# A change to a kernel

A Trainium2 kernel in raw Bass. Each change is traced through the code before it is run; then its result is given, and at the end why.

## The inputs

From the reference program:

~~~python
D_MODEL = 1024
BATCH = 1
SEQ = 512
DEPTH = 2
CTX_LEN = 256
GRID_W = 64
N_MOD = 9
D_FF = 2816
POOL_WINDOWS = (2, 4, 8, 16)
POOL_GROUP = 64
POOL_WIDTH = POOL_GROUP * len(POOL_WINDOWS)
MLA_HEADS = 4
MLA_NOPE = 64
MLA_ROPE = 32
MLA_V = 64
MLA_Q_RANK = 384
MLA_KV_RANK = 256
MLA_WIDTH = MLA_HEADS * MLA_V
DIFF_HEADS = 4
DIFF_DIM = 64
DIFF_V = 2 * DIFF_DIM
DIFF_WIDTH = DIFF_HEADS * DIFF_V
MIX_WIDTH = POOL_WIDTH + MLA_WIDTH + DIFF_WIDTH
IN_POOL = POOL_WIDTH
IN_MLA = MLA_Q_RANK + MLA_KV_RANK + MLA_ROPE
IN_DIFF = 3 * DIFF_HEADS * 2 * DIFF_DIM
IN_WIDTH = IN_POOL + IN_MLA + IN_DIFF
ROPE_BASE = 10000.0
Q_BLOCK = 128
EPS = 1e-6
kernel_name = "hymba_pool_mla_diff_macaron"
F32 = jnp.float32
_drawn_inputs = setup_inputs
def setup_inputs(seed: int = 0) -> dict:
    key = jax.random.key(seed)
    ks = iter(jax.random.split(key, 32))
    def nrm(shape, scale):
        return jax.random.normal(next(ks), shape, F32) * scale
    def gain(shape):
        return 1.0 + nrm(shape, 0.02)
    L = DEPTH
    return {
        "x": nrm((BATCH, SEQ, D_MODEL), 1.0),
        "c": nrm((BATCH, D_MODEL), 1.0),
        "ctx": nrm((BATCH, CTX_LEN, D_MODEL), 1.0),
        "c_ctx": nrm((D_MODEL,), 1.0),
        "w_mod": nrm((L, D_MODEL, N_MOD * D_MODEL), 0.5 * D_MODEL ** -0.5),
        "b_mod": nrm((L, N_MOD * D_MODEL), 0.01),
        "ffn1_norm": gain((L, D_MODEL)),
        "ffn1_w1": nrm((L, D_MODEL, D_FF), D_MODEL ** -0.5),
        "ffn1_w3": nrm((L, D_MODEL, D_FF), D_MODEL ** -0.5),
        "ffn1_w2": nrm((L, D_FF, D_MODEL), D_FF ** -0.5),
        "mix_norm": gain((L, D_MODEL)),
        "w_in": nrm((L, D_MODEL, IN_WIDTH), D_MODEL ** -0.5),
        "w_out": nrm((L, MIX_WIDTH, D_MODEL), MIX_WIDTH ** -0.5),
        "pool_w": nrm((L, len(POOL_WINDOWS), POOL_GROUP, POOL_GROUP), POOL_GROUP ** -0.5),
        "pool_scale": 1.0 + nrm((L, POOL_WIDTH), 0.1),
        "mla_q_norm": gain((L, MLA_Q_RANK)),
        "mla_w_uq": nrm((L, MLA_Q_RANK, MLA_HEADS * (MLA_NOPE + MLA_ROPE)), MLA_Q_RANK ** -0.5),
        "mla_kv_norm": gain((L, MLA_KV_RANK)),
        "mla_w_ukv": nrm((L, MLA_KV_RANK, MLA_HEADS * (MLA_NOPE + MLA_V)), MLA_KV_RANK ** -0.5),
        "diff_lambda": nrm((L, 4, DIFF_DIM), 0.1),
        "diff_subln": gain((L, DIFF_V)),
        "ffn2_norm": gain((L, D_MODEL)),
        "ffn2_w1": nrm((L, D_MODEL, D_FF), D_MODEL ** -0.5),
        "ffn2_w3": nrm((L, D_MODEL, D_FF), D_MODEL ** -0.5),
        "ffn2_w2": nrm((L, D_FF, D_MODEL), D_FF ** -0.5),
        "final_norm": gain((D_MODEL,)),
    }
def setup_inputs(seed=0):
    import zlib
    import numpy as np
    out = dict(_drawn_inputs(seed))
    spreads = {}
    factors = {'b_mod': 3.601,
     'ffn1_norm': 8.0,
     'mix_norm': 8.0,
     'pool_scale': 2.881,
     'mla_q_norm': 8.0,
     'mla_w_uq': 3.284,
     'mla_kv_norm': 8.0,
     'diff_lambda': 8.0,
     'diff_subln': 42.873,
     'ffn2_norm': 8.0,
     'final_norm': 7.956}
    for name, (base, spread) in spreads.items():
        noise = np.random.default_rng([zlib.crc32(name.encode()), seed]).standard_normal(out[name].shape)
        drawn = base * np.exp(spread * noise) if base else spread * noise
        out[name] = __import__('jax').numpy.asarray(drawn.astype(out[name].dtype))
    for name, factor in factors.items():
        out[name] = (out[name] * factor).astype(out[name].dtype)
    return out
~~~

## The kernel

This version passes the check below. Parts that the changes do not touch are left out, as marked.

~~~python
import math
from contextlib import ExitStack
import numpy as np
import concourse.bass as bass
from concourse import mybir
P = 128
D, SEQ, CTX, DEPTH = 1024, 512, 256, 2
TOK = SEQ + CTX
BLK = 512
TAIL = 320
SHIFT_AT = TOK
GRID_W = 64
# ... lines 13 to 15 left out
KD = D // P
# ... lines 17 to 23 left out
DDIM = 64
# ... lines 25 to 31 left out
UNITS_MOD = N_MOD * KD
PRO_UNITS = 2 * KD
MOD_T = 2
MOD_W = MOD_T * P
MOD_CUT = 6
LAG = 4
# ... lines 38 to 40 left out
SC_DIFF = DDIM ** -0.5
LAM_INIT = [0.8 - 0.6 * math.exp(-0.3 * i) for i in range(DEPTH)]
G_FFN1, G_MIX, G_FFN2, G_POOL, G_QN, G_KVN, G_SUB, G_LAYER = 0, 8, 16, 24, 26, 29, 31, 32
G_FINAL = DEPTH * G_LAYER
G_ROWS = G_FINAL + KD
# ... lines 46 to 49 left out
AX = mybir.AxisListType
def plan_sweeps():
    sweeps, base = [], 0
    def add(layer, what, n, kt, ctx, arg=0):
        nonlocal base
        sweeps.append(dict(layer=layer, what=what, n=n, kt=kt, ctx=ctx, arg=arg, base=base))
        base += n
    for i in range(DEPTH):
        more = i < DEPTH - 1
        for ffn in ("ffn1", "ffn2"):
            both = (ffn == "ffn1" or more,) * 2
            for g in range(GROUPS):
                add(i, ffn + "_up", FG, KD, both, g)
                add(i, ffn + "_down", KD // 2, FG, both, g)
            if ffn == "ffn1":
                add(i, "in", 2, KD, (more, more), 0)
                add(i, "in", 1, KD, (more, True), 4)
                add(i, "in", 1, KD, (True, True), 6)
                add(i, "in", 2, KD, (more, more), 8)
                add(i, "in", 4, KD, (True, True), 12)
                add(i, "out", KD // 2, KD, (more, more))
    for w in sweeps:
        w["to"] = next((v for v in sweeps if v["base"] > w["base"] and starts_norm(v)), None) if ends_step(w) else None
    return sweeps
def mod_tile(w):
    if w["layer"] == 0 and w["what"].startswith("ffn"):
        return PRO_UNITS + MOD_T * sum(v["n"] for v in plan_sweeps() if v["base"] < w["base"] and v["layer"] == 0
                                       and v["what"].startswith("ffn"))
    if w["layer"] == 1 and w["what"] == "ffn1_down" and w["arg"] == 0:
        return DEPTH * UNITS_MOD - MOD_T * w["n"]
    return None
# ... lines 81 to 100 left out
    return sum(1 for task in TASKS[:count] if task[2] == who)
# ... lines 102 to 106 left out
N_IN = sum(w["n"] for w in plan_sweeps() if w["layer"] == 0 and w["what"] == "in")
def units_before(w, what):
# ... lines 109 to 115 stand in the diff
N_COUNTS = ROWS + GRID_W + CTX
def build(nc, t, out):
    SWEEPS = plan_sweeps()
    with ExitStack() as stack:
        def sb(name, cols, dt=F32, parts=P):
            return stack.enter_context(nc.sbuf_tensor(name, [parts, cols], dt))
        def sem(name):
            return stack.enter_context(nc.semaphore(name))
        def overlay(*specs):
            with ExitStack() as s:
                return [s.enter_context(nc.sbuf_tensor(n, [P, c], dt)) for n, c, dt in specs]
# ... lines 127 to 130 left out
        ident = sb("ident", P)
        ones = sb("ones", P)
        fold = sb("fold", 32)
        mod = sb("mod", DEPTH * UNITS_MOD * 2)
        b_mod = sb("b_mod", DEPTH * UNITS_MOD)
        gains = sb("gains", G_ROWS)
        silu_c = sb("silu_c", KD * 2)
        scale_a = sb("scale_a", KD * 2)
        bias = [sb(f"bias{i}", 2) for i in range(2)]
        gate = sb("gate", KD * 2)
        neg_lam = sb("neg_lam", DEPTH)
        lam_sum = sb("lam_sum", 2 * DEPTH)
        lam_exp = sb("lam_exp", 2 * DEPTH)
        sub_gain = sb("sub_gain", DEPTH)
# ... lines 145 to 152 left out
        act_buf, hid_buf, sq = buf[0], buf[1], buf[2:4]
# ... lines 154 to 158 left out
        mod_w, mod_acc, *mod_part = overlay(("mod_w", KD * MOD_W, F32), ("mod_acc", 2 * MOD_W, F32),
                                            ("mod_part0", FG * 8 * MOD_T, F32), ("mod_part1", FG * 8 * MOD_T, F32))
# ... lines 161 to 167 stand in the diff
            ("pool_rows_lo", 2 * TOK, F32), ("cos_d", SEQ, F32), ("sin_d", SEQ, F32), ("perm_d", P, F32),
            ("perm_m", P, F32))
# ... lines 170 to 179 stand in the diff
        pair = [stack.enter_context(nc.psum_tensor(f"pair{i}", [P, 1024], F32)) for i in range(4)]
        raw_full = [sem(f"raw_full{s}") for s in range(2)]
# ... lines 182 to 184 left out
        pair_free = [sem(f"pair_free{s}") for s in range(2)]
        krope_full = sem("krope_full")
        c_full = sem("c_full")
# ... lines 188 to 199 stand in the diff
        xt_out = [sem("xt_out_act"), sem("xt_out_dve")]
        lam_ready = sem("lam_ready")
        fold_full = sem("fold_full")
# ... lines 203 to 205 left out
        mod_done = sem("mod_done")
        mod_out = sem("mod_out")
# ... lines 208 to 215 left out
        shift_ready = sem("shift_ready")
        nhi_ready = sem("nhi_ready")
        n_ready = sem("n_ready")
# ... lines 219 to 280 left out
        def norm_width(w):
            return TOK if w["what"] == "in" else width(w, 1)
        def is_krope(w, s):
            return w["what"] == "in" and w["arg"] == 6 and s == 1
        def width(w, s):
            return TOK if w["ctx"][s] else SEQ
        def tile(tensor, k, n=TOK, at=0):
            return tensor[:, bass.ds(k * TOK + at, n)]
# ... lines 289 to 299 stand in the diff
            L = w["layer"]
            chunk, gain = {"ffn1_up": (0, G_FFN1), "in": (3, G_MIX), "ffn2_up": (6, G_FFN2)}[w["what"]]
            return mod_col(L, chunk), L * G_LAYER + gain
# ... lines 303 to 324 left out
        def _(sp):
# ... lines 326 to 332 left out
            for a in range(TOK // P):
                src = t["x"][0][a * P:(a + 1) * P, :] if a < SEQ // P else t["ctx"][0][a * P - SEQ:(a + 1) * P - SEQ, :]
                sp.dma_start(x_tok[:, a * D:(a + 1) * D], src).then_inc(x_full, 16)
            for L in range(DEPTH):
                small(rows[0:UNITS_MOD, L * P:(L + 1) * P], as_rows(t["b_mod"][L]))
                for name, col in (("ffn1_norm", G_FFN1), ("mix_norm", G_MIX), ("ffn2_norm", G_FFN2),
# ... lines 339 to 341 left out
                    r0 = L * G_LAYER + col
                    small(rows[r0:r0 + v.shape[0], 2 * P:3 * P], v)
            small(rows[G_FINAL:G_ROWS, 2 * P:3 * P], as_rows(t["final_norm"]))
# ... lines 345 to 354 stand in the diff
                dst = raw_w[s][:, 0:w["kt"] * P].rearrange("p (k c) -> p k c", c=P)
# ... lines 356 to 360 left out
                else:
                    sp.dma_start(dst, cols(w, i, s)).then_inc(raw_full[s], 16)
            def load_mod(w, i, before, L):
                if w["layer"] == 0 and w["what"] == "ffn2_up" and w["arg"] == 0 and isinstance(i, int):
                    sp.wait_ge(pv_diff, N_STEPS[0])
                if not (isinstance(before, int) and before == 0):
                    sp.wait_ge(mod_sum, 2 * KD * before)
                src = t["w_mod"][L].rearrange("(k p) c -> p k c", p=P)
                sp.dma_start(mod_w[:, :].rearrange("p (k c) -> p k c", k=KD),
                             src[:, :, bass.ds((mod_tile(w) - L * UNITS_MOD + MOD_T * i) * P, MOD_W)]).then_inc(mod_full, 16)
            batches = 0
            for q, w in enumerate(SWEEPS):
                u0 = mod_tile(w)
# ... lines 374 to 379 stand in the diff
                for a, b in ((1, cut), (cut, w["n"])):
                    if a < b:
                        with sp.Fori(a, b) as i:
# ... lines 383 to 388 left out
                if w["what"] == "in" and w["arg"] == 0:
                    sp.dma_start(pool_inv, t["k_pool_inv"]).then_inc(counts_full, 16)
# ... lines 391 to 423 left out
        def _(pe):
            pe.wait_ge(c_full, 16 * 3)
            pe.transpose(pair[2][:, 0:2 * KD], c_rows[0:2 * KD, :], ident[0:2 * KD, 0:2 * KD]).then_inc(c_done, 1)
            for k in range(KD):
                if k == 0:
                    pe.wait_ge(x_full, 16 * (TOK // P))
                if k >= 2:
                    pe.wait_ge(xt_out[k % 2], k // 2)
# ... lines 432 to 437 left out
            for L in range(DEPTH):
                pe.transpose(pair[3][:, L * P:L * P + UNITS_MOD], rows[0:UNITS_MOD, L * P:(L + 1) * P],
                             ident[0:UNITS_MOD, 0:UNITS_MOD])
            pe.transpose(pair[3][:, 2 * P:2 * P + G_ROWS], rows[0:G_ROWS, 2 * P:3 * P], ident[0:G_ROWS, 0:G_ROWS])
# ... lines 442 to 460 stand in the diff
                    pe.wait_ge(std_ready, cnt["std"])
                pe.wait_ge(xsum_ready, KD * cnt["x"])
                for a, m in halves(w_cols):
                    pe.matmul(pair[3][:, a:a + m], ones[:, :], x_sum[:, a:a + m], start=True, stop=False)
                pe.wait_ge(xsq_ready, KD * cnt["x"])
                for a, m in halves(w_cols):
                    mm = pe.matmul(pair[3][:, a:a + m], ones[:, :], sq[1][:, a:a + m], start=False, stop=True)
                mm.then_inc(xsum_done, 1)
                cnt["std"] += 1
# ... lines 470 to 477 left out
            def values_mla(L, c):
# ... lines 479 to 487 left out
                for a in range(nk // P):
                    kt = k0 // P + a
# ... lines 490 to 504 left out
            def turn_diff(L, h, n):
# ... lines 506 to 508 left out
                elif h == 1:
                    pe.wait_ge(mla_out, sum(N_PIECES[:L + 1]))
                else:
                    pe.wait_ge(pt_mla, sum(N_STEPS[:L + 1]))
# ... lines 513 to 519 stand in the diff
                for wt, src in ((hi, src_hi), (hi, src_lo), (lo, src_hi)):
                    opens, closes = k == 0 and wt is hi and src is src_hi, k == w["kt"] - 1 and wt is lo
                    if down or w["what"] == "out":
                        for a, m in halves(width(w, s)):
# ... lines 524 to 533 stand in the diff
                if not (first and w["base"] == 0):
                    pe.wait_ge(pair_free[s], w["base"] + i)
            def norm_row(k):
                if k == 0:
                    pe.wait_ge(shift_ready, cnt["n"] // KD + 1)
                pe.wait_ge(n_ready, cnt["n"] + k + 1)
            def unit(w, i, s, first):
                open_slot(w, i, s, first)
                for k in range(w["kt"]):
                    if first and s == 0:
                        if w["what"].endswith("_down"):
                            pe.wait_ge(h_ready, cnt["h"] + k + 1)
# ... lines 546 to 551 stand in the diff
                    if n < KD:
                        norm_row(n)
                        row(w, n, 0)
                    if n == LAG:
                        if sums:
                            sum_stream(sums)
                        open_slot(w, 0, 1, True)
                    if n >= LAG:
                        row(w, n - LAG, 1)
# ... lines 561 to 592 left out
            def mod_fold(w):
                pe.wait_ge(fold_full, 16 * 4)
                pe.wait_ge(mod_folded, cnt["batch"])
                pe.wait_ge(mod_out, cnt["mod"])
                n = w["n"]
                for j in range(4):
                    mm = pe.matmul(pair[2][32 * j:32 * (j + 1), 0:2 * MOD_T * n], fold[:, :],
                                   mod_part[cnt["mod"] % 2][:, j:8 * MOD_T * n:4], start=True, stop=True)
                mm.then_inc(mod_done, 1)
                cnt["mod"] += 1
# ... lines 603 to 610 stand in the diff
                        sum_stream(norm_width(w))
                    if before is not None and mod_tile(before) is not None:
# ... lines 613 to 622 left out
            def mixer(L):
# ... lines 624 to 637 left out
                for a, (what, arg, _) in enumerate(TASKS):
# ... lines 639 to 653 left out
                    dst = task_start(a)
# ... lines 655 to 730 left out
                def values_diff(c):
# ... lines 732 to 739 left out
                    for a in range(nk // P):
                        kt = k0 // P + a
# ... lines 742 to 760 left out
            for q, w in enumerate(SWEEPS):
                if starts_norm(w):
# ... lines 763 to 773 stand in the diff
                if w["what"] == "in" and w["arg"] == 12 or w["what"].endswith("_up") and w["arg"] == 1:
                    cnt["n"] += KD
# ... lines 776 to 778 left out
            pe.wait_ge(n_ready, cnt["n"] + KD)
            for a in range(SEQ // P):
                if a < 2:
                    pe.wait_ge(pair_free[a], SWEEPS[-1]["base"] + SWEEPS[-1]["n"])
# ... lines 783 to 786 left out
                mm.then_inc(fin_done, 1)
        @block.scalar
# ... lines 789 to 800 stand in the diff
                if is_krope(w, s):
                    act.wait_ge(krope_full, 16 * (HEADS - 1) * (w["layer"] + 1))
                if not (first and w["base"] == 0):
                    act.wait_ge(unit_done[s], w["base"] + i)
                act.copy(hi_w[s][:, 0:w["kt"] * P], raw_w[s][:, 0:w["kt"] * P]).then_inc(hi_ready[s], 1)
# ... lines 806 to 815 left out
            def latent_rstd(L):
# ... lines 817 to 823 left out
                act.activation(rs_q[:, 0:m], rs_q[:, 0:m], ACT.Exp, scale=-0.5).then_inc(lat_rstd, 1)
            def square_x(i, s, w_cols):
                act.wait_ge(xsum_ready, KD * cnt["x"] + 2 * i + s)
                act.activation(sq[s][:, 0:w_cols], tile(x, 2 * i + s, w_cols), ACT.Square).then_inc(xsq_ready, 1)
            def std(src, w_cols, n):
# ... lines 829 to 831 left out
                act.wait_ge(log_ready, cnt["std"])
                act.activation(rstd[:, 0:w_cols], rstd[:, 0:w_cols], ACT.Exp, scale=-0.5).then_inc(std_ready, 1)
# ... lines 834 to 840 stand in the diff
                for e, a, m, of in blocks(w_cols):
                    ins = act.activation(n_hi[:, bass.ds(of(k), m)], tile(x, k, m, a), ACT.Identity,
                                         scale=scale_a[:, bass.ds(2 * k + e, 1)])
                ins.then_inc(nhi_ready, 1)
            def norm_x(w_cols, w):
                if w is not None:
                    if late_rows(w) and w["base"]:
                        before = [v for v in SWEEPS if v["layer"] == w["layer"] and v["what"] == "out"][0]
                        for s in range(2):
                            act.wait_ge(unit_done[s], before["base"] + before["n"])
# ... lines 851 to 854 left out
                        finish(before, before["n"] - 1, 1)
                        act.wait_ge(pair_free[0], before["base"] + before["n"])
# ... lines 857 to 874 stand in the diff
                if what.endswith("_up"):
                    if s == 0:
                        act.wait_ge(pair_free[0], n)
                        for e, (a, m) in parts:
                            ins = act.activation(act_buf[:, a:a + m], act_buf[:, a:a + m], ACT.Silu,
                                                 bias=bias[0][:, e:e + 1])
                        ins.then_inc(silu_done, 1)
                    else:
                        act.wait_ge(hid_ready, cnt["h"] + i + 1)
                        act.copy(tile(h_hi, i, width(w, 1)), hid_buf[:, 0:width(w, 1)]).then_inc(hhi_ready, 1)
# ... lines 885 to 932 left out
            def mixer(L):
# ... lines 934 to 938 left out
                for a, (what, arg, who) in enumerate(TASKS):
# ... lines 940 to 956 left out
                    else:
                        of, m = (mla_k, TOK) if what == "kn" else (mla_q, nq_all)
# ... lines 959 to 1017 left out
                act.activation(sub_sum[:, 0:n_steps], sub_sum[:, 0:n_steps], ACT.Exp, scale=-0.5).then_inc(sub_ready, 1)
                out_mla(n_steps - 1)
                high_mla(n_steps - 1)
                for h in range(HEADS):
# ... lines 1022 to 1028 stand in the diff
                        for k in range(KD):
                            act.wait_ge(xt_out[k % 2], k // 2 + 1)
                            square_x(k // 2, k % 2, TOK)
                        split_hi(w, 0, 0, True)
                    norm_x(norm_width(w), w)
                if w["what"] == "out":
                    mixer(w["layer"])
                sweep(q)
# ... lines 1037 to 1039 left out
            for a in range(0, SEQ // P):
                act.wait_ge(fin_done, a + 1)
                act.copy(x_tok[:, a * D:(a + 1) * D], pair[a % 2][:, :]).then_inc(fin_out, 1)
        @block.vector
        def _(dve):
            links = 0
            def link(ins):
                nonlocal links
                links += 1
                ins.then_inc(dve_chain, 1)
# ... lines 1050 to 1055 stand in the diff
                dve.tensor_copy(tile(x, k), pair[1][:, 0:TOK]).then_inc(xt_out[1], 1)
            dve.wait_ge(cols_done, 1)
# ... lines 1058 to 1076 stand in the diff
                m = w["kt"] * P
                dve.tensor_tensor(lo_w[s][:, 0:m], raw_w[s][:, 0:m], hi_w[s][:, 0:m].bitcast(F32), ALU.subtract)\
                   .then_inc(lo_ready[s], 1)
            def clear_x():
                dve.memset(x_sum[:, :], 0.0).then_inc(xsum_ready, 1)
            def add_x(i, s, w_cols):
                dve.wait_ge(xsq_ready, KD * cnt["x"] + 2 * i + s + 1)
                dve.wait_ge(xsum_ready, KD * cnt["x"] + 2 * i + s + 1)
                dve.tensor_tensor(x_sum[:, 0:w_cols], x_sum[:, 0:w_cols], sq[s][:, 0:w_cols], ALU.add)\
                   .then_inc(xsum_ready, 1)
            def wait_rstd():
                dve.wait_ge(std_ready, cnt["std"] + 1)
                cnt["std"] += 1
            def scales(w):
                shift, gain = norm_of(w)
                dve.wait_ge(mod_out, cnt["mod"])
                for e in range(2):
                    ins = dve.scalar_tensor_tensor(out=scale_a[:, e:16:2], in0=mod[:, shift + 16 + e:shift + 32:2], scalar=1.0,
                                                   in1=gains[:, gain:gain + KD], op0=ALU.add, op1=ALU.mult)
                ins.then_inc(scale_ready, 1)
                cnt["scale"] += 1
# ... lines 1098 to 1105 stand in the diff
                    ins = dve.scalar_tensor_tensor(out=n_lo[:, bass.ds(of(k), m)], in0=tile(x, k, m, a),
                                                   scalar=scale_a[:, bass.ds(2 * k + e, 1)],
                                                   in1=n_hi[:, bass.ds(of(k), m)].bitcast(F32),
                                                   op0=ALU.mult, op1=ALU.subtract)
# ... lines 1110 to 1126 stand in the diff
                    low(0, w_cols)
                    low(1, w_cols)
                split_lo(w, 0, 1)
                if late_rows(w):
# ... lines 1131 to 1133 left out
                    if mod_tile(w) is not None:
                        mod_add(w, 0, 0, KD)
# ... lines 1136 to 1142 stand in the diff
                    if s == 1 and not (isinstance(i, int) and cnt["h"] + i == 0):
# ... lines 1144 to 1150 stand in the diff
                        for e, (a, m) in enumerate(halves(m_all)):
                            ins = dve.scalar_tensor_tensor(out=hid_buf[:, a:a + m], in0=hid_buf[:, a:a + m],
# ... lines 1153 to 1155 left out
                elif what == "in":
                    before = units_before(w, "in") + i
                    dve.wait_ge(unit_done[s], n)
                    if not (isinstance(before, int) and before == 0):
# ... lines 1160 to 1169 stand in the diff
                    for e, (a, m) in enumerate(halves(m_all)):
                        xs = tile(x, 2 * i + s, m, a)
                        ins = dve.scalar_tensor_tensor(out=xs, in0=pair[s][:, a:a + m],
                                                       scalar=gate[:, bass.ds((2 * i + s) * 2 + e, 1)], in1=xs,
                                                       op0=ALU.mult, op1=ALU.add)
                    ins.then_inc(pair_free[s], 1)
# ... lines 1176 to 1185 left out
            def latent_apply(L):
                dve.wait_ge(lat_rstd, L + 1)
                for t0, nt, gain, m, r in ((T_KV, 2, G_KVN, TOK, rs_kv), (T_Q, 3, G_QN, TOK if L < DEPTH - 1 else SEQ, rs_q)):
                    for k in range(nt):
                        g = L * G_LAYER + gain + k
                        ins = dve.scalar_tensor_tensor(out=tile(proj, t0 + k, m), in0=tile(proj, t0 + k, m),
                                                       scalar=gains[:, g:g + 1], in1=r[:, 0:m], op0=ALU.mult, op1=ALU.mult)
                    ins.then_inc(applied, 1)
            def hid_low(w, i):
                m_all = width(w, 1)
# ... lines 1196 to 1198 left out
            def mod_add(w, i, k0, k1, ahead=0):
                b = cnt["batch"] + i
                if k0 == 0:
                    dve.wait_ge(mod_full, (b + 1) * 16)
                    if not (isinstance(b, int) and b == 0):
                        dve.wait_ge(mod_folded, b)
                for k in range(k0, k1):
                    for e in range(2):
                        acc, part = mod_acc[:, e * MOD_W:(e + 1) * MOD_W], mod_w[:, k * MOD_W:(k + 1) * MOD_W]
                        gain = silu_c[:, 2 * k + e:2 * k + e + 1]
                        if k == 0:
                            ins = dve.tensor_scalar(acc, part, gain, None, ALU.mult)
                        else:
                            dve.wait_ge(mod_sum, 2 * KD * b + 2 * k + e - 1)
                            ins = dve.scalar_tensor_tensor(out=acc, in0=part, scalar=gain, in1=acc,
                                                           op0=ALU.mult, op1=ALU.add)
                        ins.then_inc(mod_sum, 1)
                if k1 < KD:
                    return
                dve.wait_ge(mod_sum, 2 * KD * (b + 1))
                at = i * (8 * MOD_T)
                dve.tensor_reduce(mod_part[(cnt["mod"] + ahead) % 2][:, bass.ds(at, 8 * MOD_T)],
                                  mod_acc[:, :].rearrange("p (j f) -> p j f", f=32), AX.X, ALU.add,
                                  apply_transpose=True).then_inc(mod_folded, 1)
            def mod_evict(w):
# ... lines 1224 to 1228 left out
                bias = b_mod[:, u:u + MOD_T * n].rearrange("p (b m) -> p b m", m=MOD_T)
                for e in range(2):
                    ins = dve.tensor_tensor(cols_of[:, :, :, e], sums[:, :, e, :], bias, ALU.add)
# ... lines 1232 to 1293 left out
            def rotate(L, a, arg, nq_all):
# ... lines 1295 to 1300 left out
                ins = dve.tensor_tensor(src, buf[0][:, 0:SEQ], buf[1][:, 0:SEQ], ALU.add)
# ... lines 1302 to 1406 left out
        def _(pool):
            links = 0
            def link(ins):
                nonlocal links
                links += 1
                ins.then_inc(pool_chain, 1)
                pool.wait_ge(pool_chain, links)
            def window_sums(length, view, g):
                src, dst = pool_a, pool_b
                for level in range(1, 2 * g + 3):
                    parts = slice(64, P) if level == 2 * g + 2 else slice(0, P)
                    lo, hi = 1 << (level - 1), length - (0, 0, 1, 3, 8)[level]
# ... lines 1419 to 1421 left out
                    src, dst = dst, src
# ... lines 1423 to 1434 left out
            for L in range(DEPTH):
# ... lines 1436 to 1440 left out
                for g in range(2):
# ... lines 1442 to 1455 left out
                    ins = pool.tensor_tensor(tile(proj, g, SEQ), pool_c[:, :], tile(proj, g, SEQ), ALU.subtract)
                    if L < DEPTH - 1:
# ... lines 1458 to 1464 left out
                        ins = pool.tensor_tensor(tile(proj, g, CTX, SEQ), pool_c[:, 0:CTX], tile(proj, g, CTX, SEQ),
# ... lines 1466 to 1507 left out
~~~

## The check

Each version is built for the chip and then run in the instruction-level simulator with its race detector on. The run must end, and the outputs must be finite and agree with the reference within bounds. A version can fail by a data race, a semaphore race, a deadlock, NaN or inf, wrong values, a read of memory that it has not written, or a refusal by the build. The simulator fills memory that was never written with NaN and refuses most reads of bytes that still belong to an earlier tile. The race detector takes semaphore waits and drains, with what follows from them, as order. Queue order serves between TensorE's matmuls and transposes, except in the row-tile case below; on another engine it does not order a compute instruction's write after an earlier compute instruction's read, whatever the distance. It also counts as data races, when nothing orders them, two engines on one PSUM bank and 32-partition quadrant, reads included; two matmuls from different row tiles of one tiling mode into one bank and quadrant; and two Pool instructions in which different Q7 cores both read or both write the same 16 partitions, the cores being counted from each operand's start partition. A wait on an engine's compute instruction covers its earlier compute instructions. Most reads of SBUF or PSUM bytes last written under another tensor's name are refused, padding included.

## Change 1, to the kernel above

~~~diff
--- before.py
+++ after.py
@@ -109,7 +109,7 @@
     return sum(v["n"] for v in plan_sweeps() if v["base"] < w["base"] and v["what"].endswith(what))
 def mods_before(L):
     first = next(w["base"] for w in plan_sweeps() if w["layer"] == L and w["what"] == "in")
-    return 1 + sum(1 for v in plan_sweeps() if v["base"] < first and mod_tile(v) is not None)
+    return 2 + sum(1 for v in plan_sweeps() if v["base"] < first and mod_tile(v) is not None)
 def late_rows(w):
     return w["base"] == 0 or w["what"] == "ffn2_up"
 N_SMALL = 4 + 7 * DEPTH
@@ -161,7 +161,7 @@
         pool_a, pool_b = overlay(("pool_a", 2 * TOK, F32), ("pool_b", 2 * TOK, F32))
         v_tok = sb("v_tok", (TOK // P) * 512)
         sb("to_line", 160)
-        pro_w1, mod_rows = overlay(("pro_w1", KD * D, F32), ("mod_rows", 2 * D, F32))
+        pro_scale, = overlay(("pro_scale", KD * D, F32))
         (_, wq_n, wq_r, _, mla_x, wk_n, wk_v, cos_m, sin_m, _, cos_d, sin_d, perm_d, perm_m) = overlay(
             ("pool_rows_hi", 2 * TOK, F32), ("wq_n", 3 * 256, F32), ("wq_r", 3 * P, F32), ("rest_hi", 3 * P, F32),
             ("mla_x", 2 * TOK, F32), ("wk_n", 512, F32), ("wk_v", 512, F32), ("cos_m", SEQ, F32), ("sin_m", SEQ, F32),
@@ -170,10 +170,11 @@
         n_hi = sb("n_hi", N_COLS, F32R)
         n_lo = sb("n_lo", N_COLS, F32R)
         proj, v_mla = overlay(("proj", T_IN * TOK, F32), ("v_mla", (TOK // P) * 256, F32))
-        x_tok, pro_w2, c_rows, rows, lam_row = overlay(("x_tok", (TOK // P) * D, F32), ("pro_w2", KD * D, F32),
-                                               ("c_rows", P, F32),
-                                               ("rows", 3 * P, F32), ("lam_row", DEPTH * 4 * DDIM, F32))
-        lam_prod = sq[0]
+        x_tok, pro_shift, c_rows, rows, lam_row, silu_wide = overlay(
+            ("x_tok", (TOK // P) * D, F32), ("pro_shift", KD * D, F32), ("c_rows", P, F32), ("rows", 3 * P, F32),
+            ("lam_row", DEPTH * 4 * DDIM, F32), ("silu_wide", KD * 32, F32))
+        mod_rows = [x_tok[:, m * D:(m + 1) * D] for m in range(2)]
+        lam_prod = x_tok[:, 2 * D:2 * D + TOK]
         h_hi = sb("h_hi", FG * TOK, F32R)
         h_lo = sb("h_lo", FG * TOK, F32R)
         pt_d, pt_m, squares = (proj[:, (T_DV + i) * TOK:(T_DV + i + 1) * TOK] for i in range(3))
@@ -188,12 +189,14 @@
         c_done = sem("c_done")
         small_full = sem("small_full")
         x_full = sem("x_full")
-        pro_full = [sem("pro_full0"), sem("pro_full1")]
+        pro_full = [sem("pro_full_shift"), sem("pro_full_scale")]
         cols_done = sem("cols_done")
         ones_ready = sem("ones_ready")
         cols_out = sem("cols_out")
+        lam_out = sem("lam_out")
+        wide_zero = sem("wide_zero")
         mrow_done = sem("mrow_done")
-        mrow_out = [sem("mrow_out_act"), sem("mrow_out_dve")]
+        mrow_out = [sem("mrow_out_shift"), sem("mrow_out_scale")]
         tables_full = sem("tables_full")
         silu_ready = sem("silu_ready")
         xt_done = sem("xt_done")
@@ -289,11 +292,12 @@
         def blocks(n):
             lat = [(0, 0, 256, lambda k: k * BLK + CTX), (0, 256, 256, lambda k: KD * BLK + k * TAIL)]
             return lat + [(1, SEQ, CTX, lambda k: k * BLK)] * (n == TOK)
-        def streams(w, s):
+        def streams(w, s, extra):
             lead = 0 if w["ctx"][s] else CTX
-            return ((lead, BLK - lead, lambda k: k * BLK + lead), (BLK, 258, lambda k: KD * BLK + k * TAIL))
-        def shift_cols(tensor):
-            return tensor[:, KD * BLK:KD * BLK + KD * TAIL].rearrange("p (k c) -> p k c", c=TAIL)[:, :, 256:258]
+            return ((lead, BLK - lead, lambda k: k * BLK + lead), (BLK, 256 + extra, lambda k: KD * BLK + k * TAIL))
+        def shift_cols(part):
+            return n_hi[:, KD * BLK:KD * BLK + KD * TAIL].rearrange("p (k c) -> p k c", c=TAIL)\
+                [:, :, 256 + 2 * part:258 + 2 * part]
         def out_of(p, n):
             return [(0, SEQ, p[:, CTX:CTX + SEQ])] + [(SEQ, CTX, p[:, 0:CTX])] * (n == TOK)
         def norm_of(w):
@@ -345,10 +349,12 @@
             small(lam_row[0:1, :], t["diff_lambda"].rearrange("l a d -> (l a d)").rearrange("(o n) -> o n", o=1))
             for g in range(4):
                 sp.dma_start(fold[32 * g:32 * (g + 1), :], t["k_ident"][0:32, 0:32]).then_inc(fold_full, 16)
-            wm = t["w_mod"][0].rearrange("(k p) c -> p k c", p=P)
-            for m, dst in enumerate((pro_w1, pro_w2)):
-                sp.dma_start(dst[:, :].rearrange("p (k c) -> p k c", k=KD), wm[:, :, m * D:(m + 1) * D])\
-                  .then_inc(pro_full[m], 16)
+            def load_first_mod(m, dst):
+                wm = t["w_mod"][0].rearrange("(k p) c -> p k c", p=P)
+                for k in range(0, KD, KD // 2):
+                    sp.dma_start(dst[:, k * D:(k + KD // 2) * D].rearrange("p (k c) -> p k c", c=D),
+                                 wm[:, k:k + KD // 2, m * D:(m + 1) * D]).then_inc(pro_full[m], 16)
+            load_first_mod(1, pro_scale)
             def load_unit(w, i, s, first):
                 if not (first and w["base"] == 0):
                     sp.wait_ge(lo_ready[s], w["base"] + i)
@@ -374,6 +380,8 @@
                 if w["what"] != "out":
                     load_unit(w, 0, 0, True)
                     load_unit(w, 0, 1, True)
+                if q == 0:
+                    load_first_mod(0, pro_shift)
                 if u0 is not None:
                     load_mod(w, 0, batches, 0 if u0 < UNITS_MOD else 1)
                 cut = (UNITS_MOD - u0) // MOD_T if u0 is not None and u0 < UNITS_MOD < u0 + MOD_T * w["n"] else w["n"]
@@ -442,19 +450,22 @@
             pe.matmul(pair[3][:, 512:1024], ones[0:1, :], lam_row[0:1, :], start=True, stop=True).then_inc(cols_done, 1)
             def first_mod(m, src):
                 pe.wait_ge(silu_ready, 2)
-                pe.wait_ge(pro_full[m], 16)
-                for a in range(0, D, 512):
-                    for k in range(KD):
-                        mm = pe.matmul(pair[m][0:2, a:a + 512], silu_c[:, 2 * k:2 * k + 2],
-                                       src[:, k * D + a:k * D + a + 512], start=(k == 0), stop=(k == KD - 1))
+                for r in range(2):
+                    pe.wait_ge(pro_full[m], 16 * (r + 1))
+                    for a in range(0, D, 512):
+                        for j in range(4):
+                            k = 4 * r + j
+                            mm = pe.matmul(pair[2][32 * j:32 * (j + 1), a:a + 512], silu_wide[:, 32 * k:32 * (k + 1)],
+                                           src[:, k * D + a:k * D + a + 512], start=(r == 0), stop=(r == 1))
                 mm.then_inc(mrow_done, 1)
-            def mod_columns():
-                for m in range(2):
-                    pe.wait_ge(mrow_out[m], 1)
-                    for u in range(m * KD, (m + 1) * KD):
-                        mm = pe.transpose(pair[2][:, 2 * u:2 * u + 2], mod_rows[0:2, u * P:(u + 1) * P], ident[0:2, 0:2])
+            def mod_columns(m):
+                pe.wait_ge(fold_full, 16 * 4)
+                pe.wait_ge(mrow_out[m], 1)
+                for u in range(KD):
+                    mm = pe.matmul(pair[2][:, 2 * u:2 * u + 2], mod_rows[m][:, u * P:(u + 1) * P], fold[:, 0:2],
+                                   start=True, stop=True)
                 mm.then_inc(mod_done, 1)
-            cnt = dict(x=0, sq=0, std=0, batch=0, mod=1, n=0, h=0, s=[0, 0], step=0, oact=0, mix=0)
+            cnt = dict(x=0, sq=0, std=0, batch=0, mod=2, n=0, h=0, s=[0, 0], step=0, oact=0, mix=0)
             def sum_stream(w_cols):
                 cnt["x"] += 1
                 if cnt["std"]:
@@ -513,7 +524,7 @@
                 for a in range(0, n, P):
                     mm = pe.transpose(pair[3 - h % 2][:, a:a + P], o_diff_at(h, a), ident[:, :])
                 mm.then_inc(turned_diff, 1)
-            def row(w, k, s):
+            def row(w, k, s, part=None):
                 down = w["what"].endswith("_down")
                 src_hi, src_lo = (h_hi, h_lo) if down else (n_hi, n_lo)
                 hi, lo = hi_w[s], lo_w[s]
@@ -524,10 +535,12 @@
                             mm = pe.matmul(pair[s][:, a:a + m], wt[:, k * P:(k + 1) * P], tile(src, k, m, a),
                                            start=opens, stop=closes)
                     else:
-                        for a, m, of in streams(w, s):
+                        for n, (a, m, of) in enumerate(streams(w, s, 0 if src is src_lo else 2 if wt is lo else 4)):
+                            if part not in (None, n):
+                                continue
                             mm = pe.matmul(pair[s][:, a:a + m], wt[:, k * P:(k + 1) * P],
                                            src[:, of(k):of(k) + m], start=opens, stop=closes)
-                if k == w["kt"] - 1:
+                if k == w["kt"] - 1 and part != 0:
                     mm.then_inc(unit_done[s], 1)
             def open_slot(w, i, s, first):
                 pe.wait_ge(lo_ready[s], w["base"] + i + 1)
@@ -546,6 +559,26 @@
                         else:
                             norm_row(k)
                     row(w, k, s)
+            def opening_pair(w):
+                open_slot(w, 0, 0, True)
+                for n in range(KD + LAG):
+                    if n < KD:
+                        pe.wait_ge(n_ready, n + 1)
+                        row(w, n, 0, 0)
+                    if n == LAG:
+                        open_slot(w, 0, 1, True)
+                    if n == KD - 2:
+                        pe.wait_ge(mod_out, 1)
+                        first_mod(0, pro_shift)
+                    if n >= LAG:
+                        row(w, n - LAG, 1, 0)
+                mod_columns(0)
+                pe.wait_ge(cols_out, 1)
+                sum_stream(norm_width(w))
+                pe.wait_ge(shift_ready, 1)
+                for s in range(2):
+                    for k in range(KD):
+                        row(w, k, s, 1)
             def first_pair(w, sums):
                 open_slot(w, 0, 0, True)
                 for n in range(KD + LAG):
@@ -603,8 +636,10 @@
             def sweep(w, before):
                 if w["what"] == "out":
                     out_pair(w)
+                elif w["base"] == 0:
+                    opening_pair(w)
                 elif pairs_up(w):
-                    first_pair(w, norm_width(w) if w["base"] else 0)
+                    first_pair(w, norm_width(w))
                 else:
                     unit(w, 0, 0, True)
                     if starts_norm(w):
@@ -763,11 +798,8 @@
                     if q == 0:
                         for e in range(2):
                             pe.wait_ge(xt_out[e], KD // 2)
-                        pe.wait_ge(cols_out, 1)
-                        first_mod(0, pro_w1)
-                        sum_stream(norm_width(w))
-                        first_mod(1, pro_w2)
-                        mod_columns()
+                        first_mod(1, pro_scale)
+                        mod_columns(1)
                 if w["what"] == "out":
                     mixer(w["layer"])
                 sweep(w, SWEEPS[q - 1] if q else None)
@@ -789,12 +821,13 @@
         def _(act):
             act.wait_ge(c_done, 1)
             for e in range(2):
-                act.activation(silu_c[:, e:2 * KD:2], pair[2][:, e * KD:(e + 1) * KD], ACT.Silu).then_inc(silu_ready, 1)
+                act.activation(silu_c[:, e:2 * KD:2], pair[2][:, e * KD:(e + 1) * KD], ACT.Silu)
+                if e == 0:
+                    act.wait_ge(wide_zero, 1)
+                act.activation(silu_wide[:, e:32 * KD:32], pair[2][:, e * KD:(e + 1) * KD], ACT.Silu).then_inc(silu_ready, 1)
             for k in range(0, KD, 2):
                 act.wait_ge(xt_done, k + 1)
                 act.copy(tile(x, k), pair[0][:, 0:TOK]).then_inc(xt_out[0], 1)
-            act.wait_ge(lam_ready, 1)
-            act.activation(lam_exp[:, :], lam_sum[:, :], ACT.Exp).then_inc(lam_ready, 1)
             cnt = dict(x=0, sq=0, std=0, used=None, n=0, h=0, step=0, s=0, otmp=0, dhi=0)
             def split_hi(w, i, s, first):
                 act.wait_ge(raw_full[s], (w["base"] + i + 1) * 16)
@@ -834,7 +867,7 @@
             def shift_high(w):
                 act.wait_ge(scale_ready, cnt["n"] // KD + 1)
                 shift, _ = norm_of(w)
-                act.copy(shift_cols(n_hi), mod[:, shift:shift + 2 * KD].rearrange("p (k e) -> p k e", e=2))\
+                act.copy(shift_cols(0), mod[:, shift:shift + 2 * KD].rearrange("p (k e) -> p k e", e=2))\
                    .then_inc(shift_hi, 1)
             def high(k, w_cols):
                 act.wait_ge(scale_ready, cnt["n"] // KD + 1)
@@ -857,18 +890,25 @@
                         for k in range(2, KD):
                             high(k, w_cols)
                         cnt["n"] += KD
+                    elif w["base"] == 0:
+                        high(0, w_cols)
+                        high(1, w_cols)
+                        split_hi(w, 0, 1, True)
+                        for k in range(2, KD):
+                            high(k, w_cols)
+                        act.wait_ge(mrow_done, 2)
+                        act.copy(mod_rows[0], pair[2][:, :]).then_inc(mrow_out[0], 1)
+                        act.wait_ge(mod_out, 2)
+                        shift_high(w)
+                        cnt["n"] += KD
                     else:
                         split_hi(w, 0, 1, True)
                 cnt["x"] += 1
                 act.wait_ge(xsum_done, cnt["x"])
                 std(pair[3], w_cols, D)
                 if w is not None and w["base"] == 0:
-                    act.wait_ge(mrow_done, 1)
-                    act.copy(mod_rows[0:2, 0:D], pair[0][0:2, :]).then_inc(mrow_out[0], 1)
-                    shift_high(w)
-                    for k in range(KD):
-                        high(k, w_cols)
-                    cnt["n"] += KD
+                    act.wait_ge(lam_ready, 1)
+                    act.activation(lam_exp[:, :], lam_sum[:, :], ACT.Exp).then_inc(lam_ready, 1)
             def finish(w, i, s):
                 n, what = w["base"] + i + 1, w["what"]
                 parts = list(enumerate(halves(width(w, s))))
@@ -1022,7 +1062,6 @@
                     act.wait_ge(turned_diff, L * HEADS + h + 1)
                     act.activation(tile(n_hi, M_DIFF + h, nq_all), pair[3 - h % 2][:, 0:nq_all], ACT.Identity,
                                    scale=sub_gain[:, L:L + 1]).then_inc(mhi_ready, 1)
-            act.wait_ge(cols_out, 1)
             for q, w in enumerate(SWEEPS):
                 if starts_norm(w):
                     if q == 0:
@@ -1050,6 +1089,7 @@
                 dve.wait_ge(dve_chain, links)
             dve.memset(eps_col[:, :], EPS)
             dve.memset(ones[:, :], 1.0).then_inc(ones_ready, 1)
+            dve.memset(silu_wide[:, :], 0.0).then_inc(wide_zero, 1)
             dve.memset(x_sum[:, :], 0.0).then_inc(xsum_ready, 1)
             for k in range(1, KD, 2):
                 dve.wait_ge(xt_done, k + 1)
@@ -1058,19 +1098,27 @@
             dve.tensor_copy(b_mod[:, 0:UNITS_MOD], pair[3][:, 0:UNITS_MOD])
             dve.tensor_copy(b_mod[:, UNITS_MOD:], pair[3][:, P:P + UNITS_MOD])
             dve.tensor_copy(gains[:, :], pair[3][:, 2 * P:2 * P + G_ROWS])
-            link(dve.tensor_copy(lam_prod[:, 0:512], pair[3][:, 512:1024]))
-            lv = lam_prod[:, 0:512].rearrange("p (l two d) -> p l two d", two=2, d=DDIM)
-            products = lam_prod[:, 512:768].rearrange("p (l d) -> p l d", d=DDIM)
-            dve.tensor_tensor(products, lv[:, :, 0, :], lv[:, :, 1, :], ALU.mult).then_inc(cols_out, 1)
-            dve.wait_ge(cols_out, 1)
-            dve.tensor_reduce(lam_sum[:, :], products, AX.X, ALU.add).then_inc(lam_ready, 1)
-            dve.wait_ge(lam_ready, 2)
-            for L in range(DEPTH):
-                link(dve.tensor_tensor(neg_lam[:, L:L + 1], lam_exp[:, 2 * L + 1:2 * L + 2], lam_exp[:, 2 * L:2 * L + 1],
-                                       ALU.subtract))
-                link(dve.tensor_scalar(neg_lam[:, L:L + 1], neg_lam[:, L:L + 1], -LAM_INIT[L], None, ALU.add))
-                g = L * G_LAYER + G_SUB
-                link(dve.tensor_scalar(sub_gain[:, L:L + 1], gains[:, g:g + 1], 1.0 - LAM_INIT[L], None, ALU.mult))
+            def lam_first():
+                link(dve.tensor_copy(lam_prod[:, 0:512], pair[3][:, 512:1024]))
+                lv = lam_prod[:, 0:512].rearrange("p (l two d) -> p l two d", two=2, d=DDIM)
+                products = lam_prod[:, 512:768].rearrange("p (l d) -> p l d", d=DDIM)
+                dve.tensor_tensor(products, lv[:, :, 0, :], lv[:, :, 1, :], ALU.mult).then_inc(cols_out, 1)
+                dve.wait_ge(cols_out, 1)
+                dve.tensor_reduce(lam_sum[:, :], products, AX.X, ALU.add).then_inc(lam_ready, 1)
+            def lam_last():
+                dve.wait_ge(lam_ready, 2)
+                for L in range(DEPTH):
+                    link(dve.tensor_tensor(neg_lam[:, L:L + 1], lam_exp[:, 2 * L + 1:2 * L + 2], lam_exp[:, 2 * L:2 * L + 1],
+                                           ALU.subtract))
+                    link(dve.tensor_scalar(neg_lam[:, L:L + 1], neg_lam[:, L:L + 1], -LAM_INIT[L], None, ALU.add))
+                    g = L * G_LAYER + G_SUB
+                    link(dve.tensor_scalar(sub_gain[:, L:L + 1], gains[:, g:g + 1], 1.0 - LAM_INIT[L], None, ALU.mult))
+            def first_columns(m):
+                dve.wait_ge(mod_done, 2 - m)
+                for e in range(2):
+                    ins = dve.tensor_tensor(mod[:, 2 * m * KD + e:2 * (m + 1) * KD:2], pair[2][:, e:2 * KD:2],
+                                            b_mod[:, m * KD:(m + 1) * KD], ALU.add)
+                ins.then_inc(mod_out, 1)
             cnt = dict(x=0, std=0, n=0, scale=0, h=0, batch=0, mod=1, s=0, sp=[0, 0], ex=[0, 0], mhi=0, mix=0, mla=0)
             def split_lo(w, i, s):
                 dve.wait_ge(hi_ready[s], w["base"] + i + 1)
@@ -1098,8 +1146,8 @@
             def shift_low(w):
                 shift, _ = norm_of(w)
                 dve.wait_ge(shift_hi, cnt["scale"])
-                dve.tensor_tensor(shift_cols(n_lo), mod[:, shift:shift + 2 * KD].rearrange("p (k e) -> p k e", e=2),
-                                  shift_cols(n_hi).bitcast(F32), ALU.subtract).then_inc(shift_ready, 1)
+                dve.tensor_tensor(shift_cols(1), mod[:, shift:shift + 2 * KD].rearrange("p (k e) -> p k e", e=2),
+                                  shift_cols(0).bitcast(F32), ALU.subtract).then_inc(shift_ready, 1)
             def low(k, w_cols):
                 dve.wait_ge(nhi_ready, cnt["n"] + k + 1)
                 for e, a, m, of in blocks(w_cols):
@@ -1110,17 +1158,29 @@
                 ins.then_inc(n_ready, 1)
             def norm_x(w, w_cols):
                 if w["base"] == 0:
-                    for k in range(KD - 1):
+                    for k in range(3):
                         add_x(k // 2, k % 2, TOK)
+                    dve.wait_ge(mrow_done, 1)
+                    dve.tensor_copy(mod_rows[1], pair[2][:, :]).then_inc(mrow_out[1], 1)
+                    first_columns(1)
+                    scales(w)
                     split_lo(w, 0, 0)
-                    dve.wait_ge(mrow_done, 2)
-                    dve.tensor_copy(mod_rows[0:2, D:2 * D], pair[1][0:2, :]).then_inc(mrow_out[1], 1)
-                    dve.wait_ge(mod_done, 1)
-                    for e in range(2):
-                        ins = dve.tensor_tensor(mod[:, e:2 * PRO_UNITS:2], pair[2][:, e:2 * PRO_UNITS:2],
-                                                b_mod[:, 0:PRO_UNITS], ALU.add)
-                    ins.then_inc(mod_out, 1)
-                    scales(w)
+                    for k in range(KD):
+                        low(k, w_cols)
+                        if k == 1:
+                            split_lo(w, 0, 1)
+                        if 1 <= k < KD - 3:
+                            add_x((k + 2) // 2, k % 2, TOK)
+                    cnt["x"] += 1
+                    lam_first()
+                    first_columns(0)
+                    cnt["mod"] += 1
+                    shift_low(w)
+                    cnt["n"] += KD
+                    mod_add(w, 0, 0, KD)
+                    wait_rstd()
+                    lam_last()
+                    return
                 cnt["x"] += 1
                 if late_rows(w):
                     shift_low(w)
@@ -1136,7 +1196,8 @@
                 wait_rstd()
             def finish(w, i, s):
                 n, what = w["base"] + i + 1, w["what"]
-                m_all, bias_cols = width(w, s), pair[s][:, SHIFT_AT:SHIFT_AT + 2]
+                m_all = width(w, s)
+                bias_cols = pair[s][:, SHIFT_AT:SHIFT_AT + 4].rearrange("p (h e) -> p e h", e=2)
                 if what.endswith("_up"):
                     dst = (act_buf, hid_buf)[s]
                     dve.wait_ge(unit_done[s], n)
@@ -1144,7 +1205,7 @@
                         dve.wait_ge(h_ready, cnt["h"] + i)
                     for a, m, src in out_of(pair[s], m_all):
                         dve.tensor_tensor(dst[:, a:a + m], src, rstd[:, a:a + m], ALU.mult)
-                    dve.tensor_copy(bias[s][:, :], bias_cols).then_inc(pair_free[s], 1)
+                    dve.tensor_reduce(bias[s][:, :], bias_cols, AX.X, ALU.add).then_inc(pair_free[s], 1)
                     if s == 1:
                         dve.wait_ge(pair_free[1], n)
                         dve.wait_ge(silu_done, cnt["h"] + i + 1)
@@ -1160,10 +1221,10 @@
                         dve.wait_ge(in_done[s], before)
                     for a, m, src in out_of(pair[s], m_all):
                         dve.tensor_tensor(tile(proj, w["arg"] + 2 * i + s, m, a), src, rstd[:, a:a + m], ALU.mult)
+                    ins = dve.tensor_reduce(bias[s][:, :], bias_cols, AX.X, ALU.add)
                     if w["arg"] == T_DQ:
-                        ins = dve.tensor_scalar(bias[s][:, :], bias_cols, SC_DIFF, None, ALU.mult)
-                    else:
-                        ins = dve.tensor_copy(bias[s][:, :], bias_cols)
+                        link(ins)
+                        ins = dve.tensor_scalar(bias[s][:, :], bias[s][:, :], SC_DIFF, None, ALU.mult)
                     ins.then_inc(pair_free[s], 1)
                 else:
                     dve.wait_ge(unit_done[s], n)
~~~

### Trace

1. Hunks in order.
- `mods_before` goes from 1 + count to 2 + count.
- `pro_w1` and `mod_rows` become `pro_scale`. `pro_shift` and `silu_wide` (256 columns) join the `x_tok` overlay. `mod_rows` and `lam_prod` become views of `x_tok`.
- Semaphores: `pro_full`, `mrow_out` renamed; `lam_out`, `wide_zero` added.
- `streams` takes `extra`; `shift_cols(part)` puts both shift halves in `n_hi`.
- SP loads each first-modulation matrix as two DMAs, scale first, shift after the first `load_unit` pair.
- PE: `first_mod` on four column tiles of `pair[2]`; `mod_columns(m)` folds by matmul; `row` gains `part`; `opening_pair` is new.
- ACT: fills `silu_wide`; `high` moves before `std`; `lam_exp` moves after it.
- DVE: `lam_first`, `lam_last`, `first_columns`; a new base-0 branch of `norm_x`; the bias becomes a `tensor_reduce`.

2. Space and names. The `x_tok` overlay is 6144 + 8192 + 128 + 384 + 512 + 256 = 15616 columns. D_FF = 2816 gives 22 tiles, and two groups (`arg` 0 and 1) give FG = 11, so `h_hi` plus `h_lo` take 2 × 11 × 768 = 16896 columns and cover it. `pro_scale` is 8192 columns, under the 10240 of the former pair. `mod_rows[1]` is `x_tok` columns 1024 to 2047, written by DVE after `mrow_done` 1. That increment sits on PE after the `x_tok` transposes, so the old reads are finished. Closed.

3. Do unwritten bytes of `silu_wide` reach PE? `dve.memset(silu_wide[:, :], 0.0).then_inc(wide_zero, 1)` fills it, and ACT waits `wide_zero` 1 before writing columns `e:256:32`, eight elements from eight of `pair[2]`. `silu_ready` 2 comes after both. Closed.

4. Arithmetic of `first_mod`. For r = 0, k = j opens each of four quadrants in each of two banks; for r = 1, k = 4 + j accumulates. The Trainium skill's PSUM page states that a first matmul clears bank × quadrant, so the column tiles do not clear each other. `mod_columns` multiplies `mod_rows[m]` by `fold[:, 0:2]`, four stacked identities, summing rows 32j + e. Correct.

5. The two DMAs of `load_first_mod(1, pro_scale)` both increment `pro_full[1]` by 16 with nothing between them, and PE takes `pe.wait_ge(pro_full[m], 16 * (r + 1))`. Can 16 be met by a mixture? The skill's DMA page warns that in-flight DMAs sharing a semaphore may pass an intermediate wait before the first has landed. This is a real hazard at r = 0, a possible semaphore race. Whether the detector treats two copies of one SP queue as unordered is not settled by the printed rules. It stays open as a second candidate.

6. Shift columns. BLK + 256 = 768 = `SHIFT_AT`. The hi × hi stream covers 512 to 771, hi × lo stops at 767, and lo × hi covers 512 to 769. `"p (h e) -> p e h"` then adds hi and lo for each e. TAIL 320 holds 260. `n_lo` columns from 256 on are no longer read. Closed.

7. `x_sum` handshake at the opening. ACT at q = 0, printed and unchanged, runs `for k in range(KD): act.wait_ge(xt_out[k % 2], k // 2 + 1)`, then `square_x(k // 2, k % 2, TOK)`, and only then `split_hi(w, 0, 0, True)` and `norm_x`. `square_x` waits `xsum_ready` ≥ k while `cnt["x"]` is 0. The opening memset raises `xsum_ready` to 1, and each `add_x` adds 1.
- k = 0: needs 0, passes. k = 1: needs 1, passes. k = 2: needs 2, after add 0.
- k = 4: needs 4, after adds 0, 1 and 2.
- k = 5: needs 5, after add 3.
- k = 7: needs 7, after add 5.

8. DVE in the new branch: `for k in range(3): add_x(k // 2, k % 2, TOK)` brings `xsum_ready` to 1 + 3 = 4. Then come `wait_ge(mrow_done, 1)`, the row copy, `first_columns(1)`, `scales(w)` and `split_lo(w, 0, 0)`. Its wait is `dve.wait_ge(hi_ready[s], w["base"] + i + 1)`, which is `hi_ready[0]` ≥ 1. Who raises it? `act.copy(hi_w[s]...).then_inc(hi_ready[s], 1)` inside `split_hi`, which ACT reaches after square 7.

9. Is add 3 issued elsewhere first? `if 1 <= k < KD - 3: add_x((k + 2) // 2, k % 2, TOK)` gives adds 3, 4, 5 and 6 at k = 1 to 4, all after `split_lo(w, 0, 0)` on the same queue. Add 3 also follows `low(0)` and `low(1)`, which need `nhi_ready` from `high`, later still on ACT. So ACT stands at square 5 with `xsum_ready` 4 against 5, and DVE stands at `split_lo` with `hi_ready[0]` 0 against 1. Each wait needs an instruction queued behind the other. Formerly seven adds preceded `split_lo`, raising the count to 8 and letting every square run.

10. Could another increment free it? `clear_x` also raises `xsum_ready`, but it is a DVE instruction and DVE is blocked in order. Its call sites are left out; an extra early call would break `sum_stream`, whose wait of 8 equals the memset plus seven adds (3 + 4 here), with `sq[1]` summed directly as the eighth. No other printed line raises `hi_ready[0]`.

11. Remaining places. PE waits in `open_slot(w, 0, 0, True)` for `lo_ready[0]`, behind the stuck `split_lo`. `lam_first` reads `pair[3]` before `sum_stream`, guarded by `pe.wait_ge(cols_out, 1)`. `first_mod(0)` overwrites `pair[2]` after `mod_out` 1, and `mod_columns(0)` after `mrow_out[0]`. Reading `b_mod` on DVE is ordered by the `xsum_ready` waits of adds 1 and 2. The T_DQ bias has a `link` between the reduce and the scaling.

12. Weighing. The cycle of steps 7 to 9 holds on every schedule and stops ACT, DVE and PE in the first sweep. The shared `pro_full` count of step 5 is met earlier in time, but its report depends on how the detector orders the two copies, so it ranks second. The forecast is that the run does not end.

Verdict before the run: it deadlocks (chance of passing: 3 in 100).

### Result

The version failed with a semaphore race.

~~~text
SemaphoreRace: PE (I-1014) waits for semaphore $116 pro_full_scale >= 16, which can be met by SP (I-83) (incremented it to 16) and also by SP (I-84) (incremented it to 32): on hardware the wait may pass after either.
~~~

## Trying a fix

Step 5 found it: SP's two copies, I-83 and I-84, both raise `pro_full_scale`, so PE's I-1014 can meet 16 from either half. `pro_full_shift` has the same slip. Each half needs its own semaphore. Steps 7 to 9's separate cycle needs adds 3 to 5 before `split_lo`.

~~~diff
--- before.py
+++ after.py
@@ -190,5 +190,5 @@
         small_full = sem("small_full")
         x_full = sem("x_full")
-        pro_full = [sem("pro_full_shift"), sem("pro_full_scale")]
+        pro_full = [[sem(f"pro_full_{what}{r}") for r in range(2)] for what in ("shift", "scale")]
         cols_done = sem("cols_done")
         ones_ready = sem("ones_ready")
@@ -354,5 +354,5 @@
                 for k in range(0, KD, KD // 2):
                     sp.dma_start(dst[:, k * D:(k + KD // 2) * D].rearrange("p (k c) -> p k c", c=D),
-                                 wm[:, k:k + KD // 2, m * D:(m + 1) * D]).then_inc(pro_full[m], 16)
+                                 wm[:, k:k + KD // 2, m * D:(m + 1) * D]).then_inc(pro_full[m][k // (KD // 2)], 16)
             load_first_mod(1, pro_scale)
             def load_unit(w, i, s, first):
@@ -452,5 +452,5 @@
                 pe.wait_ge(silu_ready, 2)
                 for r in range(2):
-                    pe.wait_ge(pro_full[m], 16 * (r + 1))
+                    pe.wait_ge(pro_full[m][r], 16)
                     for a in range(0, D, 512):
                         for j in range(4):
@@ -1165,4 +1165,6 @@
                     first_columns(1)
                     scales(w)
+                    for k in range(3, KD - 2):
+                        add_x(k // 2, k % 2, TOK)
                     split_lo(w, 0, 0)
                     for k in range(KD):
@@ -1170,6 +1172,6 @@
                         if k == 1:
                             split_lo(w, 0, 1)
-                        if 1 <= k < KD - 3:
-                            add_x((k + 2) // 2, k % 2, TOK)
+                        if k == 2:
+                            add_x(3, 0, TOK)
                     cnt["x"] += 1
                     lam_first()
~~~

Each half of both matrices now has one semaphore with one increment of 16, so no other copy can meet the wait. Adds 0 to 5 bring `xsum_ready` to 7, square 7 runs, and `split_hi` frees `split_lo`; add 6 keeps the total at 8. Two more semaphores are taken. Left-out `clear_x` calls, tuned to the old opening order, remain the main risk. Chance of passing: 72 in 100.

The patched version passed the check.

The pass confirms one semaphore per half and an opening that ends; no run tested the two mends apart, and the patched version was not run on a chip. They cure both faults. Adds 3 to 5 no longer run among the `low` calls. "needs adds 3 to 5 before `split_lo`" is too strong: ACT could instead run `split_hi(w, 0, 0, True)` after square 4 and the later squares among `high`. The forecast's "tuned to the old opening order" guesses at left-out lines.

## Why change 1 failed

The deciding rule is the check's semaphore-race rule: for a wait for at least a count, an increment that the wait did not count, but that could help to meet it in place of one that it counted, must be ordered after the wait or after the increments that it counted. For PE's wait for 16, whichever copy's 16 is counted, the other's is ordered after neither. Before the change each matrix came by one DMA, so 16 was the full count. The wait for 32 needs both copies and is sound.

The Trainium skill's DMA page gives the hardware ground: up to 16 engines each add 1, and two DMAs in flight on one semaphore can fill an intermediate count. A chip could therefore multiply with parts of `pro_scale` that have not landed; not run.

The cycle falls under the rule that the run must end: two in-order queues stop when each waits for an increment queued behind the other's wait. Seven adds ahead of `split_lo` kept them apart before the change.

The trace in hindsight. Step 5 found the exact pair and cited the right warning, but closed with "is not settled by the printed rules". The message settles it: the check fails such a wait.

Step 12 then put it second although "met earlier in time". DVE reaches the stuck `split_lo(w, 0, 0)` only after `dve.wait_ge(mrow_done, 1)`, and PE raises `mrow_done` only after passing its `pro_full` waits. The deadlock thus lies behind the race.

The cycle of steps 7 to 9 recounts correctly: square 5 needs `xsum_ready` 5, and DVE stops at 4. No run shows it, since the only failing run reported the race and the patched version mends both.

To carry over. When one load is split into several DMAs in flight on one semaphore, check every wait below the full total: an intermediate count does not say which DMA landed. When two faults are found, trace which wait stands in front of the other before ranking them.
